# A change to a kernel

A Trainium2 kernel in raw Bass. Each change is traced through the code before it is run; then its result is given, and at the end why.

## The inputs

From the reference program:

~~~python
D_MODEL = 1024
BATCH = 1
SEQ = 512
DEPTH = 2
CHUNK = 64
N_META = 16
D_FF = 2816
N_BRANCH = 3
BRANCH_W = 512
RW_HEADS = 8
RW_HEAD = 64
RW_LORA_W = 64
RW_LORA_A = 64
RW_LORA_G = 128
RW_COLS = 3 * BRANCH_W + RW_LORA_W + RW_LORA_A + RW_LORA_G
RW_GN_EPS = 64e-5
ML_HEADS = 4
ML_HEAD = 128
ML_CONV = 4
ML_CHUNK = 64
ML_COLS = 4 * BRANCH_W + 2 * ML_HEADS
DSA_HEADS = 8
DSA_HEAD = 64
DSA_LATENT = 128
IDX_HEADS = 8
IDX_HEAD = 64
TOPK_MAX = 256
QBLOCK = 128
DSA_COLS = BRANCH_W + DSA_LATENT + IDX_HEADS * IDX_HEAD + IDX_HEAD + IDX_HEADS
GATE_COLS = N_BRANCH * D_MODEL
N_IN = RW_COLS + ML_COLS + DSA_COLS + GATE_COLS
NORM_EPS = 1e-6
kernel_name = "hybrid_rwkv7_mlstm_dsa_macaron_encoder"
_drawn_inputs = setup_inputs
def setup_inputs(seed: int = 0) -> dict:
    key = jax.random.key(seed)
    ks = iter(jax.random.split(key, 32))
    f32 = jnp.float32
    def nrm(shape, scale):
        return jax.random.normal(next(ks), shape, f32) * scale
    return {
        "x": nrm((BATCH, SEQ, D_MODEL), 1.0),
        "meta_tokens": nrm((N_META, D_MODEL), 1.0),
        "norm_gain": 1.0 + nrm((DEPTH, 6, D_MODEL), 0.02),
        "ffn_w_in": nrm((DEPTH, 2, D_MODEL, 2 * D_FF), D_MODEL ** -0.5),
        "ffn_w_out": nrm((DEPTH, 2, D_FF, D_MODEL), D_FF ** -0.5),
        "w_in": nrm((DEPTH, D_MODEL, N_IN), D_MODEL ** -0.5),
        "rw_mu": jax.random.uniform(next(ks), (DEPTH, RW_COLS), f32),
        "rw_w0": jnp.linspace(-6.5, -1.5, BRANCH_W, dtype=f32) + nrm((DEPTH, BRANCH_W), 0.1),
        "rw_w_up": nrm((DEPTH, RW_LORA_W, BRANCH_W), RW_LORA_W ** -0.5),
        "rw_a0": nrm((DEPTH, BRANCH_W), 0.1),
        "rw_a_up": nrm((DEPTH, RW_LORA_A, BRANCH_W), RW_LORA_A ** -0.5),
        "rw_g_up": nrm((DEPTH, RW_LORA_G, BRANCH_W), RW_LORA_G ** -0.5),
        "rw_k_k": 0.85 + nrm((DEPTH, BRANCH_W), 0.02),
        "rw_k_a": 1.0 + nrm((DEPTH, BRANCH_W), 0.02),
        "rw_r_k": nrm((DEPTH, RW_HEADS, RW_HEAD), 0.1),
        "rw_gn_gain": 1.0 + nrm((DEPTH, BRANCH_W), 0.02),
        "rw_gn_bias": nrm((DEPTH, BRANCH_W), 0.02),
        "ml_conv_w": nrm((DEPTH, ML_CONV, 2 * BRANCH_W), ML_CONV ** -0.5),
        "ml_conv_b": nrm((DEPTH, 2 * BRANCH_W), 0.02),
        "ml_i_bias": nrm((DEPTH, ML_HEADS), 0.1),
        "ml_f_bias": jnp.linspace(3.0, 6.0, ML_HEADS, dtype=f32) + nrm((DEPTH, ML_HEADS), 0.1),
        "ml_norm_gain": 1.0 + nrm((DEPTH, BRANCH_W), 0.02),
        "dsa_kv_norm": 1.0 + nrm((DEPTH, DSA_LATENT), 0.02),
        "dsa_w_uk": nrm((DEPTH, DSA_HEADS, DSA_HEAD, DSA_LATENT), DSA_HEAD ** -0.5),
        "dsa_w_uv": nrm((DEPTH, DSA_HEADS, DSA_LATENT, DSA_HEAD), DSA_LATENT ** -0.5),
        "w_branch": nrm((DEPTH, N_BRANCH, BRANCH_W, D_MODEL), BRANCH_W ** -0.5),
        "w_out": nrm((DEPTH, D_MODEL, D_MODEL), D_MODEL ** -0.5),
    }
def setup_inputs(seed=0):
    import zlib
    import numpy as np
    out = dict(_drawn_inputs(seed))
    spreads = {}
    factors = {'rw_k_k': 3.073,
     'rw_gn_gain': 2.938,
     'ml_conv_b': 2.812,
     'ml_i_bias': 64.0,
     'ml_norm_gain': 2.836,
     'dsa_kv_norm': 3.766}
    for name, (base, spread) in spreads.items():
        noise = np.random.default_rng([zlib.crc32(name.encode()), seed]).standard_normal(out[name].shape)
        drawn = base * np.exp(spread * noise) if base else spread * noise
        out[name] = __import__('jax').numpy.asarray(drawn.astype(out[name].dtype))
    for name, factor in factors.items():
        out[name] = (out[name] * factor).astype(out[name].dtype)
    return out
~~~

## The kernel

This version passes the check below. Parts that the changes do not touch are left out, as marked.

~~~python
import math
from contextlib import ExitStack
import numpy as np
import concourse.bass as bass
from concourse import mybir
F32 = mybir.dt.float32
F32R = mybir.dt.float32r
ALU = mybir.AluOpType
ACT = mybir.ActivationFunctionType
AX = mybir.AxisListType.X
ds = bass.ds
P = 128
D_MODEL, SEQ, N_META, DEPTH, D_FF = 1024, 512, 16, 2, 2816
T = SEQ + N_META
H2 = T // 2
KD = D_MODEL // P
KF = D_FF // P
BW = 512
RW_COLS, ML_COLS = 1792, 2056
C_IG = RW_COLS + 2048
C_DSA = RW_COLS + ML_COLS
C_KIDX = C_DSA + BW + P + 512
C_GATE = C_KIDX + 64 + 8
# ... lines 24 to 26 left out
CH = 16
GC = 3
NC = T // CH
NG = T // (CH * GC)
# ... lines 31 to 33 left out
G_NORM, G_CONVW, G_CONVB, G_MU, G_W0, G_A0, G_KK, G_KA, G_RK, G_GG, G_GB, G_MLN, G_KVN = (
    0, 48, 80, 88, 102, 106, 110, 114, 118, 122, 126, 130, 134)
G_END = 135
T_R, T_K, T_V, T_WA, T_G = 0, 4, 8, 12, 13
# ... lines 38 to 43 stand in the diff
    def __init__(self, t0):
        self.t0 = t0
        self.a, self.n = (2, H2) if t0 == 0 else (1, T - t0)
    def span(self, a):
        return slice(self.t0 + a * self.n, self.t0 + (a + 1) * self.n)
    def of(self, ap):
        return ap[:, self.t0:T].rearrange("p (a n) -> p a n", a=self.a)
WHOLE, TOKENS = Cut(0), Cut(N_META)
# ... lines 52 to 65 left out
def build_program(nc, x, meta_tokens, norm_gain, ffn_w_in, ffn_w_out, w_in, rw_mu, rw_w0, rw_w_up,
# ... lines 67 to 70 left out
    with ctx:
# ... lines 72 to 76 left out
        def S(name):
            if name not in named:
                if len(named) == len(signals):
                    signals.append(sem(f"signal{len(signals)}"))
                named[name] = signals[len(named)]
            return named[name]
        def sb(stack, name, shape, dt=F32, side="left"):
            names[name] = names.get(name, 0) + 1
            return stack.enter_context(nc.sbuf_tensor(f"{name}_{names[name]}", shape, dt, side=side))
        PS = ctx.enter_context(nc.psum_tensor("PS", [P, 8, 512], F32))
# ... lines 87 to 91 left out
        ident = sb(ctx, "ident", [P, P])
# ... lines 93 to 103 left out
        act_evac, dve_evac = sem("act_evac"), sem("dve_evac")
# ... lines 105 to 137 left out
        def halves(ap):
            return ap.rearrange("p (a n) -> p a n", a=2)
# ... lines 140 to 172 left out
        def phase_start(st):
            xt = sb(st, "xt", [P, 5, D_MODEL])
            firstp = Params(st)
            with nc.Block() as block:
                @block.sync
                def _(sp):
                    sp.dma_start(xt[0:N_META, 0, :], meta_tokens).then_inc(S("tokens_come0"), 16)
# ... lines 180 to 183 left out
                def _(g):
# ... lines 185 to 188 left out
                    g.sem_inc(S("ident"), 1)
# ... lines 190 to 215 left out
                def _(pe):
                    pe.wait_ge(S("ident"), 1)
# ... lines 218 to 239 left out
        class Lead:
# ... lines 241 to 247 left out
            def gain(self, k):
# ... lines 249 to 252 left out
            def scalar(self, act, between=None):
# ... lines 254 to 259 left out
                for k in range(KD):
                    act.wait_ge(S("h_new"), k + 1)
                    if self.later:
                        nc.scalar.activation(uh[:, k], h[:, k], ACT.Copy, scale=self.gain(k)).then_inc(S("u_high"), 1)
                    if k >= 2:
                        act.wait_ge(S("h_summed"), k - 1)
                    nc.scalar.activation(self.ring[k % 2], h[:, k], ACT.Square).then_inc(S("squares"), 1)
# ... lines 267 to 271 left out
                else:
                    self.root(act, 1)
                    for k in range(KD):
                        act.wait_ge(S("normed"), k + 1)
                        nc.scalar.activation(uh[:, k], self.ring[k % 4], ACT.Copy).then_inc(S("u_high"), 1)
# ... lines 277 to 309 left out
            def factor(self, v, own, x):
# ... lines 311 to 371 left out
        class Out:
# ... lines 373 to 378 left out
            def put(self, act, m, ready):
                cut = self.cut
                ps = PS[:, 2 * (m % 4):2 * (m % 4) + cut.a, 0:cut.n]
                act.wait_ge(self.done, ready)
# ... lines 383 to 386 left out
                nc.scalar.activation(cut.of(ssq[:, m % 2]), ps, ACT.Square).then_inc(S("out_squares"), 1)
# ... lines 388 to 399 left out
        def phase_ffn(hh, hl, l, which, pre, gain, cut):
            with ExitStack() as st:
# ... lines 402 to 415 left out
                with nc.Block() as block:
# ... lines 417 to 502 left out
                    def _(act):
                        def high(n, turn, r, nk):
# ... lines 505 to 507 left out
                            nc.scalar.activation(WH[:, r, 0:nk], W[:, r, 0:nk], ACT.Copy).then_inc(S("high"), 1)
                        def silu(i, j):
                            act.wait_ge(S("gate_out"), 2 * i + j + 1)
                            nc.scalar.activation(sg[:, j, cut.t0:T], sg[:, j, cut.t0:T], ACT.Silu).then_inc(act_evac, 1)
# ... lines 512 to 534 left out
                    def _(v):
# ... lines 536 to 538 left out
                        with v.Fori(0, NI) as i:
                            for j in range(2):
                                ps = lambda s: PS[:, 4 * j + 2 * s:4 * j + 2 * s + cut.a, 0:cut.n]
# ... lines 542 to 551 left out
                                v.wait_ge(act_evac, 2 * i + j + 1)
# ... lines 553 to 555 left out
                                part = lambda t: t[:, ds(2 * i + j, 1), cut.t0:T].rearrange("p a n -> p (a n)")
                                nc.vector.tensor_copy(part(hh), of_hid).then_inc(S("hidden_high"), 1)
# ... lines 558 to 565 left out
                            nextp.out(v, PS[:, 0])
            clear()
# ... lines 568 to 574 stand in the diff
            yl = sb(st, "y_low", [P, 4, T], F32R)
            part = sb(st, "part", [P, 2, T])
            gt = sb(st, "gt", [P, 4, T])
# ... lines 578 to 593 stand in the diff
                @block.sync
                def _(sp):
                    for u, (kind, s, m, k0) in enumerate(units):
# ... lines 597 to 611 left out
                def _(act):
                    def high(u):
                        act.wait_ge(landed[u % R], 16 * (u // R))
                        act.wait_ge(done, u - R + 1)
                        nc.scalar.activation(WH[:, u % R], W[:, u % R], ACT.Copy).then_inc(S("high"), 1)
                    def y_high(s):
                        if s:
# ... lines 619 to 628 stand in the diff
                        if R <= u < NU:
# ... lines 630 to 640 stand in the diff
                            out.put(act, m, u - R + 1)
                @block.tensor
                def _(pe):
# ... lines 644 to 650 stand in the diff
                            dst, x, high_, low_, nk = gate_ps(n), k0, uh, ul, KD
                        elif kind == "b":
                            if q >= 2:
                                pe.wait_ge(S("multiplied"), q - 1)
                            dst, x, high_, low_, nk = branch_ps(q), 0, yh, yl, 4
                        else:
                            if k0 == 0:
                                if m < 2:
                                    pe.wait_ge(act_evac, NG - 1 + m)
                                elif m < 4:
                                    pe.wait_ge(S("multiplied"), 3 * KD - 3 + m)
# ... lines 662 to 664 left out
                        for j in range(4):
                            if kind == "b" and m == 0:
                                pe.wait_ge(S("y_low"), 4 * s + j + 1)
                            if kind == "o" and m == 0:
                                pe.wait_ge(S("mixture"), k0 + j + 1)
# ... lines 670 to 673 left out
                        last.then_inc(done, 1)
# ... lines 675 to 678 left out
                def _(v):
                    own = Chain(v, dve_own)
                    tt = nc.vector.tensor_tensor
                    def y_low(s):
                        for k in range(4):
                            v.wait_ge(S("y_high"), 4 * s + k + 1)
                            tt(yl[:, k, cut.t0:T], y_of[s][:, k, cut.t0:T], yh[:, k, cut.t0:T].bitcast(F32), ALU.subtract).then_inc(S("y_low"), 1)
                    y_low(0)
                    out.gains(v)
                    for m in range(KD):
                        v.wait_ge(done, at_unit["b", 0, m, 0] + 1)
                        v.wait_ge(S("first_gate"), m + 1)
                        tt(cut.of(gates[:, m]), branch_ps(m), cut.of(gates[:, m]), ALU.mult).then_inc(S("multiplied"), 1)
# ... lines 692 to 702 stand in the diff
                            if s == 2:
                                own(nc.vector.tensor_copy(mh[:, m, cut.t0:T], x))
                                tt(ml[:, m, cut.t0:T], x, mh[:, m, cut.t0:T].bitcast(F32), ALU.subtract).then_inc(S("mixture"), 1)
# ... lines 706 to 733 left out
        def phase_rwkv(pj, pj_dsa, tok, y_of, l, st):
# ... lines 735 to 767 left out
            def put(act, i, ps):
                if i < nrw:
                    t = ORDER[i]
                    if i >= RAW:
                        act.wait_ge(S("mixed"), i - RAW + 1)
                    nc.scalar.activation(halves(raw[:, i % RAW]), ps, ACT.Copy)
                    return nc.scalar.activation(halves(pj[:, t]), ps, ACT.Copy, scale=omm[:, t:t + 1])
                t = i - nrw
                n = P if t < 9 else 80
                return nc.scalar.activation(halves(pj_dsa[0:n, t]), ps[0:n], ACT.Copy)
            columns = [((0, P * t, P),) for t in ORDER] + [((0, C_DSA + P * t, P),) for t in range(9)] + [
                ((0, C_KIDX, 72), (72, C_IG, 8))]
            dense = Dense(early, w_in[ds(l, 1)].rearrange("a (k p) n -> p (a k) n", p=P), columns, put, (4, 6), True)
            small = pj_dsa[:, 9]
            slot = lambda i: PS[:, 2 * (i % 2):2 * (i % 2) + 2, 0:H2]
            with nc.Block() as block:
                @block.sync
                def _(sp):
                    for u in range(dense.RING):
# ... lines 787 to 789 left out
                    for u in range(dense.RING, dense.units):
                        dense.load(sp, u)
                    sp.wait_ge(S("small_turned"), 1)
                    sp.dma_start(small[64:P], small[0:64]).then_inc(loaded2, 16)
# ... lines 794 to 802 left out
                def _(v):
# ... lines 804 to 809 left out
                    def mix(i):
                        t = ORDER[i]
                        v.wait_ge(S("d_out"), i + 1)
# ... lines 813 to 861 left out
                def _(act):
# ... lines 863 to 878 left out
                    nc.scalar.activation(th[0:64], pj[0:64, T_WA], ACT.Tanh).then_inc(S("th"), 1)
# ... lines 880 to 919 left out
                def _(pe):
# ... lines 921 to 962 left out
                    pe.wait_ge(S("d_out"), dense.tiles)
# ... lines 964 to 991 left out
            flat = lambda t: t.rearrange("p a n -> p (a n)")
# ... lines 993 to 995 left out
            with nc.Block() as block:
                @block.vector
                def _(v):
                    own = Chain(v, dve_own)
                    tt = nc.vector.tensor_tensor
                    def add_inputs(p, c):
# ... lines 1002 to 1004 left out
                        tt(state[:], sps, nn[:, c], ALU.add).then_inc(S("state"), 1)
                    nc.vector.memset(state[:], 0.0).then_inc(S("state"), 1)
                    for g in range(NG):
# ... lines 1008 to 1028 left out
                        tt(za[:], zps, zb[:], ALU.add).then_inc(S("powers"), 1)
                        v.wait_ge(S("last_factor"), g + 1)
                        tt(zb[:], zps, za[:], ALU.add).then_inc(S("inverse"), 1)
# ... lines 1032 to 1184 left out
            with nc.Block() as block:
# ... lines 1186 to 1189 left out
                def _(v):
# ... lines 1191 to 1209 left out
                    def gated(m):
                        v.wait_ge(S("joined"), m + 1)
                        v.wait_ge(S("gates"), m + 1)
# ... lines 1213 to 1244 left out
                def _(pe):
# ... lines 1246 to 1268 left out
                    def gates(m):
# ... lines 1270 to 1292 left out
        class Dense:
            UK, RING = 4, 3
# ... lines 1295 to 1323 left out
            def load(self, sp, u):
                r = u % self.RING
                if u >= self.RING:
                    sp.wait_ge(S("d_split"), u - self.RING + 1)
                if u >= self.units:
                    sp.dma_start(self.W[:, r], self.ahead[u - self.units]).then_inc(landed[r], 16)
                    return
                t, k0 = self.order[u]
# ... lines 1332 to 1334 left out
            def high(self, act, u):
                r = u % self.RING
                act.wait_ge(landed[r], self.arrivals[u])
                if u >= self.RING:
                    act.wait_ge(S("d_unit"), u - self.RING + 1)
                nc.scalar.activation(self.WH[:, r], self.W[:, r], ACT.Copy).then_inc(S("d_high"), 1)
# ... lines 1341 to 1345 left out
            def lows(self, g, count):
                while self.lowered < min(self.units, count):
                    self.low(g, self.lowered)
                    self.lowered += 1
# ... lines 1350 to 1369 left out
            def blocks(self, pe, n):
                for i in range(self.given, self.given + n):
                    u = i // self.UK
                    t, k0 = self.order[u]
                    if i % self.UK == 0:
                        pe.wait_ge(S("d_split"), u + 1)
                        if k0 == 0 and self.freed[t]:
                            pe.wait_ge(S("d_out"), self.freed[t])
                    self.product(u, i % self.UK)
                self.given += n
            def after(self, act, given, whole=True, upto=None):
                while whole and KD * (self.emptied + 1) <= given:
                    t = self.emptied
                    act.wait_ge(S("d_unit"), self.per * (t + 1))
                    bank = self.bank[t]
                    self.put(act, t, PS[:, bank:bank + self.cut.a, 0:self.cut.n]).then_inc(S("d_out"), 1)
                    self.emptied += 1
# ... lines 1387 to 1393 stand in the diff
            wuk = sb(st, "wuk", [P, 4, P])
            wuv = sb(st, "wuv", [P, H, 64])
# ... lines 1396 to 1401 left out
            lg = sb(st, "lg", [P, 3, T])
            pt = sb(st, "pt", [P, 2, 5, P])
            stat = sb(st, "stat", [P, 3, 4])
            sq = lg[:, 2]
# ... lines 1406 to 1424 stand in the diff
            with nc.Block() as block:
                @block.sync
                def _(sp):
# ... lines 1428 to 1431 left out
                    sp.dma_start(wuv[:], dsa_w_uv[ds(l, 1)].rearrange("o h c d -> c (o h) d")).then_inc(loaded, 16)
# ... lines 1433 to 1435 left out
                def _(pe):
                    def index(j, hd):
                        t0, n = QT[j + 1]
                        s, b, q = j * H + hd, 64 * (hd % 2), hd % 2
                        if hd >= 2:
                            pe.wait_ge(S("relu"), s - 1)
                        elif j:
                            pe.wait_ge(S("logits_out"), (j - 1) * H + 7 + hd)
                        for k0, k1 in spans(t0 + n):
                            last = nc.tensor.matmul(flat(2 * q)[0:n, k0:k1], pj[b:b + 64, QI + hd // 2, t0:t0 + n],
                                                    pj[b:b + 64, KI, k0:k1], start=True, stop=True)
                        last.then_inc(S("index"), 1)
                    def logits(j, hd):
                        t0, n = QT[j]
                        e, q = j * H + hd, hd % 2
                        if hd < 2 and j + 1 < NQ:
                            pe.wait_ge(S("relu"), j * H + 7 + hd)
                        elif e >= 2:
                            pe.wait_ge(S("logits_out"), e - 1)
                        for k0, k1 in spans(t0 + n):
                            last = nc.tensor.matmul(flat(2 * q)[0:n, k0:k1], qlat[:, hd, t0:t0 + n],
                                                    pj[:, CKV, k0:k1], start=True, stop=True)
                        last.then_inc(S("logits"), 1)
                    def turn(j, hd):
                        n = QT[j][1]
                        e = j * H + hd
# ... lines 1462 to 1469 stand in the diff
                            last = nc.tensor.transpose(dst, lg[0:n, e % 3, k0:k0 + kn], ident[0:n, 0:n])
                        last.then_inc(S("probs_turned"), 1)
                    def values(j, a):
# ... lines 1473 to 1477 left out
                        for m in range(j + 1):
                            k0, kn = QT[m]
# ... lines 1480 to 1486 left out
                    for a in range(2):
                        last = nc.tensor.matmul(PS[:, a, 0:H2], ones[:], sq[:, a * H2:(a + 1) * H2],
# ... lines 1489 to 1491 left out
                    for hd in range(H):
                        b, m = 64 * (hd % 2), hd % 2 + 1
                        if hd >= 2:
                            pe.wait_ge(S("qlat"), hd - 1)
                        for a in range(2):
                            last = nc.tensor.matmul(PS[:, 2 * m + a, 0:H2], wuk[b:b + 64, hd // 2],
                                                    pj[b:b + 64, Q0 + hd // 2, a * H2:(a + 1) * H2],
                                                    start=True, stop=True)
                        last.then_inc(S("qlat_made"), 1)
                    dense.blocks(pe, START[0])
                    pe.wait_ge(S("ckv"), 1)
                    pe.wait_ge(S("qlat"), H)
                    for j, (t0, n) in enumerate(QT):
                        nc.tensor.matmul(PS[0:n, j], pj[:, CKV, t0:t0 + n], wuv[:].rearrange("p a d -> p (a d)"),
                                         start=True, stop=True).then_inc(S("vh_made"), 1)
                    pe.wait_ge(S("vh"), 4)
                    index(0, 0)
                    index(0, 1)
                    dense.blocks(pe, START[1])
                    for j, (t0, n) in enumerate(QT):
# ... lines 1512 to 1521 stand in the diff
                            before, between = share(j * H + hd)
                            what = ahead(j, hd + 2)
                            if what:
                                (logits if what[0] == "logits" else index)(*what[1:])
                            dense.blocks(pe, before)
# ... lines 1527 to 1531 left out
                def _(act):
                    def relus(j, hd):
                        s, q = j * H + hd, hd % 2
                        n1, nk1 = QT[j + 1][1], sum(QT[j + 1])
                        act.wait_ge(S("index"), s + 1)
# ... lines 1537 to 1566 left out
                    def values_out(j, a):
                        t0, n = QT[j]
                        act.wait_ge(S("value_made"), j * H // 2 + a + 1)
                        nc.scalar.activation(y_of[2][:, a, t0:t0 + n], PS[:, 5, 0:n], ACT.Copy).then_inc(S("y"), 1)
                    nc.scalar.activation(sq, ckv, ACT.Square).then_inc(S("ckv_squares"), 1)
# ... lines 1572 to 1581 left out
                    for j, (t0, n) in enumerate(QT):
                        if j + 1 < NQ:
                            if j == 0:
                                relus(0, 0)
                                relus(0, 1)
                                dense.after(act, START[0] + START[1])
# ... lines 1588 to 1590 left out
                                values_out(j - 1, H // 2 - 1)
                            else:
# ... lines 1593 to 1598 stand in the diff
                        for hd in range(H):
                            if hd + 1 < H:
                                exponentials(j, hd + 1)
                            if j + 1 < NQ:
# ... lines 1603 to 1611 left out
                def _(v):
# ... lines 1613 to 1636 left out
                    nc.vector.scalar_tensor_tensor(out=ckv, in0=ckv, scalar=prm[:, G_KVN:G_KVN + 1], in1=rs[:],
                                                   op0=ALU.mult, op1=ALU.mult).then_inc(S("ckv"), 1)
# ... lines 1639 to 1641 left out
                    own(nc.vector.memset(bias[:, 0, 0:N_META], 0.0))
# ... lines 1643 to 1645 left out
                    dense.lows(v, dense.RING + START[0] // dense.UK)
                    for j, (t0, n) in enumerate(QT):
# ... lines 1648 to 1653 stand in the diff
                            q = e % 3
                            v.wait_ge(S("logits"), e + 1)
                            if e >= 3:
                                v.wait_ge(S("probs_turned"), e - 2)
                            own(nc.vector.tensor_tensor_reduce(
                                out=lg[0:n, q, 0:nk], in0=flat(2 * (hd % 2))[0:n, 0:nk], in1=bias[0:n, j % 2, 0:nk],
# ... lines 1660 to 1665 left out
                        for hd in range(H):
# ... lines 1667 to 1676 left out
                                                        ALU.mult).then_inc(S("probs"), 1)
                            if hd + 2 < H:
# ... lines 1679 to 1694 stand in the diff
            msum = sb(st, "msum", [4, T])
            weights = sb(st, "weights", [P, T])
# ... lines 1697 to 1705 left out
            den, floor = (sb(st, n, [P, 4 * len(ST_)]) for n in ("den", "floor"))
            hq = cv[:, MQ:MQ + 4]
# ... lines 1708 to 1716 stand in the diff
            given = [sum(START) + sum(PER_STEP[0:e + 1]) for e in range(len(steps))]
            assert given[-1] == KD * dense.tiles
# ... lines 1719 to 1729 left out
            with nc.Block() as block:
# ... lines 1731 to 1737 left out
                def _(pe):
# ... lines 1739 to 1749 left out
                    def values(e):
# ... lines 1751 to 1753 left out
                        if i == 0 and hd == 1:
                            pe.wait_ge(S("d_out"), dense.tiles)
# ... lines 1756 to 1777 left out
                    def spread_factor(hd):
                        pe.wait_ge(S("factor"), hd + 1)
# ... lines 1780 to 1784 left out
                    for g in range(2):
                        for j, (t0, n) in enumerate(QT):
                            b, c = (1, 0) if j == 4 else (0, t0)
                            last = nc.tensor.transpose(PS[0:4, 2 * g + b, c:c + n], tok[0:n, j, 8 + 4 * g:12 + 4 * g],
                                                       ident[0:n, 0:n])
                    last.then_inc(S("gates_turned"), 1)
                    for j, (t0, n) in enumerate(ST_):
                        if j >= 2:
# ... lines 1793 to 1799 stand in the diff
                    dense.blocks(pe, START[0] - KD)
                    pe.wait_ge(S("a"), 1)
                    for j, (t0, n) in enumerate(ST_):
                        last = nc.tensor.transpose(PS[0:n, 0, 4 * j:4 * j + 4], tmp4[:, t0:t0 + n], ident[0:4, 0:4])
                    last.then_inc(S("a_turned"), 1)
                    dense.blocks(pe, START[1])
# ... lines 1806 to 1825 left out
                    for e, (hd, i) in enumerate(steps):
                        if e == 0:
                            pe.wait_ge(S("d_out"), 6)
# ... lines 1829 to 1856 left out
                def _(v):
                    own = Chain(v, dve_own)
                    tt = nc.vector.tensor_tensor
# ... lines 1860 to 1938 left out
                    def factor(hd):
                        r = rq[:, hd::4]
                        tt(r, r, den[:, hd::4], ALU.mult).then_inc(S("factor"), 1)
# ... lines 1942 to 1987 left out
                def _(act):
                    own = Chain(act, act_own)
                    def v_out(j):
                        n = ST_[j][1]
                        act.wait_ge(S("v_turned"), j + 1)
                        nc.scalar.activation(vt[0:n, j], PS[0:n, 4 + j % 2, :], ACT.Copy).then_inc(S("v_out"), 1)
# ... lines 1994 to 2009 left out
                    nc.scalar.activation(pj[:, MO:MO + 4], pj[:, MO:MO + 4], ACT.Sigmoid).then_inc(S("o_gate"), 1)
# ... lines 2011 to 2015 left out
                    for hd in range(H):
                        act.wait_ge(S("spread"), hd + 1)
                        nc.scalar.activation(halves(nmb[:, hd]), pair(SPREAD[hd]), ACT.Copy).then_inc(S("spread_out"), 1)
# ... lines 2019 to 2024 left out
                    def sums_out(hd):
                        act.wait_ge(S("summed"), NS * (hd + 1))
                        nc.scalar.activation(hy[:, hd], shifted(out_bank(hd)), ACT.Copy).then_inc(S("sums_out"), 1)
# ... lines 2028 to 2033 left out
                    for e, (hd, i) in enumerate(steps):
# ... lines 2035 to 2038 left out
                        if i == 1:
# ... lines 2040 to 2042 left out
                            nc.scalar.activation(weights[:], ss[:, (e - 1) % 2], ACT.Copy).then_inc(S("weights"), 1)
# ... lines 2044 to 2057 left out
        for l in range(DEPTH):
            after = WHOLE if l + 1 < DEPTH else TOKENS
            def ffn(which, gain, cut):
                with ExitStack() as st:
                    hh = sb(st, "hidden_high", [P, KF, T], F32R)
                    hl = sb(st, "hidden_low", [P, KF, T], F32R)
                    phase_ffn(hh, hl, l, which, G_NORM + KD * 4 * which, gain, cut)
            ffn(0, G_NORM + KD, WHOLE)
            with ExitStack() as outer:
                y_dsa = sb(outer, "y_dsa", [P, 4, T])
                y_of = (fo[:, 0:4], fo[:, 4:8], y_dsa[:])
                tok = sb(outer, "tok", [P, 5, 16], side="right")
                with ExitStack() as late:
                    with ExitStack() as front:
                        pj_dsa = sb(front, "pj_dsa", [P, 10, T])
                        with ExitStack() as st:
# ... lines 2074 to 2088 stand in the diff
                    debug(nc, "y_dsa", y_dsa, l)
# ... lines 2090 to 2096 stand in the diff
        run(phase_end)
_INS = ["x", "meta_tokens", "norm_gain", "ffn_w_in", "ffn_w_out", "w_in", "rw_mu", "rw_w0", "rw_w_up", "rw_a0",
        "rw_a_up", "rw_g_up", "rw_k_k", "rw_k_a", "rw_r_k", "rw_gn_gain", "rw_gn_bias", "ml_conv_w", "ml_conv_b",
# ... lines 2100 to 2113 left out
~~~

## The check

Each version is built for the chip and then run in the instruction-level simulator with its race detector on. The run must end, and the outputs must be finite and agree with the reference within bounds. A version can fail by a data race, a semaphore race, a deadlock, NaN or inf, wrong values, a read of memory that it has not written, or a refusal by the build. The simulator fills memory that was never written with NaN and refuses most reads of bytes that still belong to an earlier tile. The race detector takes semaphore waits and drains, with what follows from them, as order. Queue order serves between TensorE's matmuls and transposes, except in the row-tile case below; on another engine it does not order a compute instruction's write after an earlier compute instruction's read, whatever the distance. It also counts as data races, when nothing orders them, two engines on one PSUM bank and 32-partition quadrant, reads included; two matmuls from different row tiles of one tiling mode into one bank and quadrant; and two Pool instructions in which different Q7 cores both read or both write the same 16 partitions, the cores being counted from each operand's start partition. A wait on an engine's compute instruction covers its earlier compute instructions. Most reads of SBUF or PSUM bytes last written under another tensor's name are refused, padding included.

## Change 1, to the kernel above

~~~diff
--- before.py
+++ after.py
@@ -38,6 +38,7 @@
 T_MQ, T_MK, T_MV, T_MO = 14, 18, 22, 26
 T_DQ, T_CKV, T_QI = 30, 34, 35
 NPROJ = 39
+EARLY = 4
 QT = [(0, N_META)] + [(N_META + P * j, P) for j in range(SEQ // P)]
 ST_ = [(s, min(P, T - s)) for s in range(0, T, P)]
 class Cut:
@@ -568,7 +569,7 @@
         def branch_blocks(l):
             wb = w_branch[ds(l, 1)].rearrange("a g (k p) n -> p (a g k) n", p=P)
             return [wb[:, 0:4, m * P:(m + 1) * P] for m in range(KD)]
-        def phase_merge(gates, y_of, mh, ml, ring, l, gain, cut, st):
+        def phase_merge(gates, vg, y_of, mh, ml, ring, l, gain, cut, st):
             R = 4
             W, WH, WL = ring
             yh = sb(st, "y_high", [P, 4, T], F32R)
@@ -578,16 +579,19 @@
             wv = w_in[ds(l, 1)].rearrange("a (k p) n -> p (a k) n", p=P)
             wo = w_out[ds(l, 1)].rearrange("a (k p) n -> p (a k) n", p=P)
             wb = w_branch[ds(l, 1)].rearrange("a g (k p) n -> p (a g k) n", p=P)
+            made = lambda s, m: (s - 1) * KD + m - EARLY
             units = [("b", 0, m, 0) for m in range(KD)]
             for s in (1, 2):
                 for m in range(KD):
-                    units += [("g", s, m, 0), ("g", s, m, 4), ("b", s, m, 0)]
+                    if made(s, m) >= 0:
+                        units += [("g", s, m, 0), ("g", s, m, 4)]
+                    units += [("b", s, m, 0)]
             units += [("o", 0, m, k0) for m in range(KD) for k0 in (0, 4)]
             NU = len(units)
             at_unit = {u: i for i, u in enumerate(units)}
             gate_ps = lambda n: PS[:, 2 * (n % 2):2 * (n % 2) + cut.a, 0:cut.n]
             branch_ps = lambda q: PS[:, 4 + 2 * (q % 2):4 + 2 * (q % 2) + cut.a, 0:cut.n]
-            NG = 2 * KD
+            NG = 2 * KD - EARLY
             done = S("unit_done")
             out = Out(st, gain, 1.0, done, cut)
             with nc.Block() as block:
@@ -619,10 +623,11 @@
                             act.wait_ge(done, at_unit["b", s - 1, KD - 1, 0] + 1)
                         for k in range(4):
                             nc.scalar.activation(yh[:, k, cut.t0:T], y_of[s][:, k, cut.t0:T], ACT.Copy).then_inc(S("y_high"), 1)
-                    def gate(n):
-                        act.wait_ge(done, at_unit["g", 1 + n // KD, n % KD, 4] + 1)
+                    def gate(s, m):
+                        n = made(s, m)
+                        act.wait_ge(done, at_unit["g", s, m, 4] + 1)
                         if n >= 4:
-                            act.wait_ge(S("multiplied"), KD + n - 3)
+                            act.wait_ge(S("multiplied"), s * KD + m - 3)
                         nc.scalar.activation(cut.of(gt[:, n % 4]), gate_ps(n), ACT.Sigmoid).then_inc(act_evac, 1)
                     y_high(0)
                     for u in range(NU + R):
@@ -630,11 +635,14 @@
                             high(u)
                         if u < KD:
                             nc.scalar.activation(gates[:, u, cut.t0:T], gates[:, u, cut.t0:T], ACT.Sigmoid).then_inc(S("first_gate"), 1)
+                        elif u < KD + EARLY:
+                            x = vg[:, u - KD, cut.t0:T]
+                            nc.scalar.activation(x, x, ACT.Sigmoid).then_inc(S("first_gate"), 1)
                         if u < R:
                             continue
                         kind, s, m, k0 = units[u - R]
                         if kind == "g" and k0:
-                            gate((s - 1) * KD + m)
+                            gate(s, m)
                         if kind == "b" and m == KD - 1 and s < 2:
                             y_high(s + 1)
                         if kind == "o" and k0:
@@ -644,7 +652,7 @@
                     for u, (kind, s, m, k0) in enumerate(units):
                         if u >= R:
                             pe.wait_ge(S("split"), u - R + 1)
-                        n, q = (s - 1) * KD + m, s * KD + m
+                        n, q = made(s, m), s * KD + m
                         if kind == "g":
                             if k0 == 0 and n >= 2:
                                 pe.wait_ge(act_evac, n - 1)
@@ -692,11 +700,15 @@
                     for s in (1, 2):
                         y_low(s)
                         for m in range(KD):
-                            n, q = (s - 1) * KD + m, s * KD + m
+                            n, q = made(s, m), s * KD + m
                             x = gates[:, m, cut.t0:T]
                             v.wait_ge(done, at_unit["b", s, m, 0] + 1)
-                            v.wait_ge(act_evac, n + 1)
-                            tt(cut.of(part[:, q % 2]), branch_ps(q), cut.of(gt[:, n % 4]), ALU.mult
+                            if n >= 0:
+                                v.wait_ge(act_evac, n + 1)
+                            else:
+                                v.wait_ge(S("first_gate"), KD + m + 1)
+                            factor = gt[:, n % 4] if n >= 0 else vg[:, m]
+                            tt(cut.of(part[:, q % 2]), branch_ps(q), cut.of(factor), ALU.mult
                                ).then_inc(S("multiplied"), 1)
                             v.wait_ge(S("multiplied"), q + 1)
                             own(tt(x, x, part[:, q % 2, cut.t0:T], ALU.add))
@@ -1387,7 +1399,7 @@
                 while self.split < min(upto or self.all_units, given // self.UK + self.RING):
                     self.high(act, self.split)
                     self.split += 1
-        def phase_dsa(pj, tok, pj_ml, y_of, l, st):
+        def phase_dsa(pj, tok, of_ml, y_of, l, st):
             H = 8
             Q0, CKV, QI, KI = 0, 4, 5, 9
             qlat = sb(st, "qlat", [P, H, T])
@@ -1406,19 +1418,23 @@
             flat = lambda b: PS[:, b:b + 2].rearrange("p a n -> p (a n)")
             ckv = pj[:, CKV]
             NQ = len(QT)
-            put = lambda act, t, ps: nc.scalar.activation(halves(pj_ml[:, t]), ps, ACT.Copy)
+            put = lambda act, t, ps: nc.scalar.activation(
+                halves(of_ml[t] if t < 16 else pj[:, Q0 + t - 16]), ps, ACT.Copy)
             dense = Dense(st, w_in[ds(l, 1)].rearrange("a (k p) n -> p (a k) n", p=P),
-                          [((0, RW_COLS + P * t, P),) for t in range(16)], put, (6,))
+                          [((0, RW_COLS + P * t, P),) for t in range(16)] +
+                          [((0, C_GATE + P * t, P),) for t in range(EARLY)], put, (6,))
             START = (8, 4, 4)
+            TURN = (0, 8, 8, 8, 0)
             TWO, THREE = ((2, 2), (2, 2)), ((1, 2), (1, 2), (1, 1))
-            PER_STEP = (TWO + THREE + TWO + TWO + THREE + TWO + TWO) * 2 + ((0, 0),) * H
+            PER_STEP = (THREE + THREE + TWO) * NQ
             share = lambda e: PER_STEP[e]
-            given_after = [sum(START) + sum(sum(share(i)) for i in range(e + 1)) for e in range(NQ * H)]
-            assert given_after[-1] == 16 * KD
+            given_after = [sum(START) + sum(TURN[0:e // H + 1]) + sum(sum(share(i)) for i in range(e + 1))
+                           for e in range(NQ * H)]
+            assert given_after[-1] == dense.tiles * KD
             def spans(nk):
                 return ((0, min(nk, 512)),) + (((512, nk),) if nk > 512 else ())
             def meta(j):
-                return PS[0:N_META, 6, 0:P] if j == NQ - 1 else PS[0:N_META, 4, 3 * P:4 * P]
+                return PS[0:N_META, 5, P:2 * P] if j == NQ - 1 else PS[0:N_META, 4, 3 * P:4 * P]
             def ahead(j, hd):
                 return ("logits", j, hd) if hd < H else ("index", j + 1, hd - H) if j + 2 < NQ else (
                     "logits", j + 1, hd - H) if j + 1 < NQ else None
@@ -1462,8 +1478,6 @@
                         pe.wait_ge(S("probs"), e + 1)
                         if e >= 1:
                             pe.wait_ge(S("probs_turned_out"), e)
-                        if hd == 0 and j == NQ - 1:
-                            pe.wait_ge(S("d_out"), dense.tiles)
                         for m in range(j + 1):
                             k0, kn = QT[m]
                             dst = meta(j)[:, 0:n] if m == 0 else PS[0:kn, 4, (m - 1) * P:(m - 1) * P + n]
@@ -1512,10 +1526,12 @@
                         if j + 1 < NQ:
                             index(j, 2)
                             index(j, 3)
-                            if j == 0:
-                                dense.blocks(pe, START[2])
-                            for hd in range(4, H):
-                                index(j, hd)
+                            dense.blocks(pe, TURN[j] // 2 if j else START[2])
+                            index(j, 4)
+                            index(j, 5)
+                            dense.blocks(pe, TURN[j] // 2)
+                            index(j, 6)
+                            index(j, 7)
                             logits(j, 0)
                             logits(j, 1)
                         for hd in range(H):
@@ -1593,6 +1609,8 @@
                                 dense.after(act, sum(START))
                             for hd in range(4, H):
                                 relus(j, hd)
+                            if j:
+                                dense.after(act, given_after[j * H - 1] + TURN[j])
                         else:
                             values_out(j - 1, H // 2 - 1)
                         exponentials(j, 0)
@@ -1648,6 +1666,8 @@
                         nk = t0 + n
                         more = j + 1 < NQ
                         if more:
+                            if j:
+                                dense.lows(v, dense.RING + given_after[j * H - 1] // dense.UK)
                             scores(j + 1)
                         def maxima(hd):
                             e = j * H + hd
@@ -1679,16 +1699,16 @@
                                 maxima(hd + 2)
                             if more:
                                 select(j + 1)
-                            dense.lows(v, dense.RING + (given_after[e - 1] if e else sum(START)) // dense.UK)
+                            dense.lows(v, dense.RING + (given_after[e - 1] + (TURN[j] if hd == 0 else 0) if e else sum(START)) // dense.UK)
                         if more:
                             nk1 = sum(QT[j + 1])
                             b1 = bias[:, (j + 1) % 2]
                             own(nc.vector.tensor_scalar(b1[:, 0:nk1], score[:, 0:nk1], TAKEN, NEG,
                                                         ALU.not_equal, ALU.mult))
                             own(nc.vector.memset(b1[0:64, nk1 - 64:nk1], NEG))
-        def phase_mlstm(pj, tok, gates, y_of, ring, l, cut, st):
+        def phase_mlstm(pj, vg, tok, gates, y_of, ring, l, cut, st):
             H = 4
-            MQ, MK, MV, MO = 0, 4, 8, 12
+            MQ, MK, MO = 0, 4, 8
             NS = len(ST_)
             cv = sb(st, "cv", [P, 8, T])
             vt = sb(st, "vt", [P, NS, BW])
@@ -1708,9 +1728,10 @@
             rq = sb(st, "ml_rq", [P, 4 * len(ST_)])
             flat = lambda b: PS[:, b:b + 2].rearrange("p a n -> p (a n)")
             hy = y_of[1]
-            put = lambda act, t, ps: nc.scalar.activation(cut.of(gates[:, t]), ps, ACT.Copy)
+            put = lambda act, t, ps: nc.scalar.activation(
+                cut.of(gates[:, EARLY + t] if t < KD - EARLY else vg[:, t - (KD - EARLY)]), ps, ACT.Copy)
             dense = Dense(st, w_in[ds(l, 1)].rearrange("a (k p) n -> p (a k) n", p=P),
-                          [((0, C_GATE + P * t, P),) for t in range(KD)], put, (6, 2, 6, 2, 6, 2, 6, 6), ring=ring, ahead=branch_blocks(l)[0:4], cut=cut)
+                          [((0, C_GATE + P * (EARLY + t), P),) for t in range(KD)], put, (6, 2, 6, 2, 6, 2, 6, 6), ring=ring, ahead=branch_blocks(l)[0:4], cut=cut)
             steps = [(hd, i) for hd in range(H) for i in range(NS)]
             START = (16, 6, 34)
             PER_STEP = (2, 2, 2, 1, 1) + (0,) * (len(steps) - NS)
@@ -1793,7 +1814,7 @@
                             pe.wait_ge(S("v_out"), j - 1)
                         for m in range(4):
                             last = nc.tensor.transpose(PS[0:n, 4 + j % 2, m * P:(m + 1) * P],
-                                                       pj[:, MV + m, t0:t0 + n], ident[:])
+                                                       vg[:, m, t0:t0 + n], ident[:])
                         last.then_inc(S("v_turned"), 1)
                     dense.blocks(pe, KD)
                     pe.wait_ge(S("gates_in"), 2)
@@ -2074,15 +2095,18 @@
                             pj = sb(st, "pj_rw", [P, 14, T])
                             phase_rwkv(pj, pj_dsa, tok, y_of, l, st)
                             clear()
-                        pj_ml = sb(late, "pj_ml", [P, 16, T], side="right")
+                        vg = sb(outer, "vg", [P, EARLY, T], side="right")
+                        pj_ml = sb(late, "pj_ml", [P, 12, T], side="right")
+                        of_ml = ([pj_ml[:, t] for t in range(8)] + [vg[:, t] for t in range(4)] +
+                                 [pj_ml[:, 8 + t] for t in range(4)])
                         with ExitStack() as st:
-                            phase_dsa(pj_dsa, tok, pj_ml, y_of, l, st)
+                            phase_dsa(pj_dsa, tok, of_ml, y_of, l, st)
                         clear()
+                    gates = sb(outer, "gates", [P, KD, T])
                     ring = tuple(sb(outer, n, [P, 4, 4, P], dt)
                                  for n, dt in (("W", F32), ("W_high", F32R), ("W_low", F32R)))
-                    gates = sb(outer, "gates", [P, KD, T])
                     with ExitStack() as st:
-                        phase_mlstm(pj_ml, tok, gates, y_of, ring, l, after, st)
+                        phase_mlstm(pj_ml, vg, tok, gates, y_of, ring, l, after, st)
                     clear()
                 if debug is not None:
                     debug(nc, "fo", fo, l)
@@ -2090,7 +2114,7 @@
                 mh = sb(outer, "mixed_high", [P, KD, T], F32R)
                 ml = sb(outer, "mixed_low", [P, KD, T], F32R)
                 with ExitStack() as st:
-                    phase_merge(gates, y_of, mh, ml, ring, l, G_NORM + 3 * KD, after, st)
+                    phase_merge(gates, vg, y_of, mh, ml, ring, l, G_NORM + 3 * KD, after, st)
                 clear()
             ffn(1, G_NORM + 5 * KD, after)
         run(phase_post_norm)
~~~

### Trace

1. The hunks in order.
 - Hunk 1 adds `EARLY = 4`.
 - The `phase_merge` hunks take `vg`, define `made(s, m) = (s-1)*8 + m - 4`, drop the "g" units of s=1, m=0..3, set `NG` to 12, and retarget the waits on `act_evac`, `multiplied` and `first_gate`.
 - The `phase_dsa` hunks send dense tiles 0..15 to `of_ml` and tiles 16..19 to `pj[:, Q0 + t - 16]`. They also change `PER_STEP`, add `TURN`, move `meta(4)` from bank 6 to bank 5 columns 128:256, drop a `d_out` wait, and add `after`/`lows` calls.
 - The `phase_mlstm` hunks read v from `vg`, set MO to 8, and send gate tiles 4..7 to `gates[:, 4..7]` and tiles 8..11 to `vg`.
 - The driver hunk allocates `vg` (right, outer), a 12-row `pj_ml`, and `gates` before `ring` instead of after it.

2. Merge counts. `made(1,0) = -4`, `made(1,3) = -1`, `made(1,4) = 0`, `made(2,7) = 11`, so 12 gates are produced, matching `NG = 12`. For n=4 (s=2, m=0... check: `made(2,0) = 4`) the gate waits `multiplied >= 2*8 + 0 - 3 = 13`. The previous user of `gt[:, 0]` is n=0, which is s=1, m=4, q=12, the 13th multiply. The slot is free. For n=11, `multiplied >= 20` covers q=19 (s=2, m=3, n=7), the earlier user of slot 3. That closes.

3. Merge PSUM. `gate_ps(n)` alternates on n; the PE waits `act_evac >= n - 1`, so n=2 waits for gate 0. For the "o" units, m=0 waits `act_evac >= NG - 1 = 11` and m=1 waits 12. Banks 0 and 2 were last used by n=10 and n=11, so the parity still matches. The "b" waits on q are untouched.

4. Early factors in merge. The `first_gate` loop gives 8 increments on `gates`, then 4 on `vg` for u=8..11, placed one per u. DVE waits `first_gate >= KD + m + 1`, that is 9..12 for s=1, m=0..3. Each covers its own `vg[:, m]`. Could ACT reach u=11 only after something that needs those products? At u=11, ACT's `put`/`gate` work concerns `units[7]`, a "b" unit of s=0, and `y_high(1)` waits only for that unit. PE's units 0..7 depend on `multiplied` q-1 for s=0, which needs at most the first six `first_gate` values. No cycle appears.

5. DSA block totals. `THREE` gives 3+3+2 = 8 and `TWO` gives 4+4 = 8, so one j holds 8 entries and 24 blocks; five give 120. `sum(START)` is 16 and `sum(TURN)` is 24, total 160 = 20*8. The assert holds. `PER_STEP` has 40 entries, as many as NQ*H.

6. DSA turn blocks. At j=0 PE gives `START[2]` = 4 and then `TURN[0]//2 = 0`; at j=1..3 it gives 4 and 4. ACT's added `dense.after(act, given_after[j*H - 1] + TURN[j])` counts the same blocks: j=1 gives 16+24+8 = 48. `relus(j, 4..7)` come before that `after`, while PE places four blocks before index(j,4). Those four blocks need splits: the look-ahead of RING=3 units beyond what was given (40/4 + 3 = 13 units) covers units 10 and 11. A tile boundary can ask for `d_out` of the previous tile: 40 blocks is exactly five tiles, so the first turn block needs tile 4 emptied, and the earlier `after` at e=7 with 40 given would empty it. Its exact call is among the lines left out, so it is taken as unproven but consistent.

7. `meta(4)` in bank 5. Does PE's transpose into `PS[0:16, 5, 128:256]` meet ACT's `values_out` reading `PS[:, 5, 0:n]`? This is one bank and one quadrant, so distinct columns give no protection: the PSUM page of the Trainium skill says pairs on one bank and quadrant collide whatever the columns. For hd=0, `turn` waits `probs`, which needs `exponentials(4, 0)`, and ACT runs `values_out(3, 3)` before that; ordered. For hd 1..7 the order rests on `probs_turned_out` and on where `values` and `values_out` stand, in lines left out. This stays a possibility only. The removed `d_out` wait protected bank 6, which meta no longer uses.

8. Writes to `pj_dsa[:, 0..3]`. Tiles 16..19 are evacuated onto rows that held Q. PE reads `pj[b:b+64, Q0 + hd // 2]` in the qlat matmuls, before any dense block. The put waits `d_unit`, raised by a later TensorE instruction, which covers the earlier reads. No overwrite hazard.

9. mLSTM. `of_ml` puts q and k in `pj_ml[:, 0..7]`, v in `vg`, and o in `pj_ml[:, 8..11]`, matching MQ=0, MK=4, MO=8 and `vg[:, m, t0:t0 + n]`. Dense tiles 4..7 overwrite `vg`; their puts wait `d_unit` of blocks issued after all v transposes, so those reads are covered. `vg` is then gate tiles 8..11, that is s=1, m=0..3, as merge expects.

10. Who writes `gates[:, 0..3]`? In mLSTM, `put` writes `cut.of(gates[:, EARLY + t] if t < KD - EARLY else vg[...])`. For t=0..3 that is `gates[:, 4..7]`; for t=4..7 it is `vg[:, 0..3]`. None of the eight tiles touches `gates[:, 0..3]`. Gate columns 0..3 were produced only in DSA, by `halves(... pj[:, Q0 + t - 16])`, where `pj` is `pj_dsa`.

11. Does any instruction move them? The diff adds no copy from `pj_dsa` to `gates`. The driver explains the design: `pj_dsa` is the first left allocation of `front`, after `y_dsa`. Once `front` closes, `gates` becomes the first left allocation of `outer`. `gates` therefore starts at the same address, `[P, 8, T]` over `[P, 10, T]`, with equal row stride. That is why `gates` moved ahead of `ring`. Rows 0..3 hold the right numbers physically.

12. Is that inheritance accepted? Each `sb` call creates a differently named tensor, `pj_dsa_n` and `gates_n`. In merge, `nc.scalar.activation(gates[:, u, cut.t0:T], gates[:, u, cut.t0:T], ACT.Sigmoid)` at u=0 reads `gates[:, 0]`, last written as `pj_dsa[:, 0]`. The check refuses most reads of bytes last written under another tensor's name. The read happens in layer 0 on every schedule.

13. Space. DSA and mLSTM trade 16 rows for 12+4. Merge grows by 4*528*4 = 8448 bytes of `vg`; the total cannot be formed from the printed lines. The right-hand stack releases `pj_ml` before `vg`, in order.

14. Weighing. The certain fault is the read of `gates[:, 0..3]` in the first merge, which relies on bytes left under the name `pj_dsa`. The bank 5 sharing in DSA would come earlier but is only possible, resting on unseen lines. The forecast is a refusal of that first sigmoid's read, as bytes still belonging to an earlier tensor.

Verdict before the run: it reads memory that it has not written, or goes out of bounds (chance of passing: 5 in 100).

### Result

The version failed with a data race.

~~~text
PsumBankConflict: PSUM bank conflict (core 0): Activation READ(PS) and the earlier PE WRITE(PS) both use PSUM bank 5, partitions 0-31, and nothing orders them: the earlier instruction is PE instruction #7978 and engine Activation is only synchronized with PE instructions through #7969.
Prior Instruction I-9757 :  PE Matmult wait:S[signal16]>=34 out=[dt.float32@PS_set+2688:[[4096, 16], [1, 128]]] in=[dt.float32@ident_1_set:[[128, 128], [1, 128]], dt.float32@lg_1_set+528:[[1584, 128], [1, 16]]] start_tensor_calc=True stop_tensor_calc=True is_transpose=True tile_size=(128, 32) tile_position=(0, 0) 
Current Instruction I-10505 : ACT Activation wait:S[signal17]>=17 out=[dt.float32@y_dsa_1_set+400:[[2112, 128], [1, 128]]] in=[dt.float32@PS_set+2560:[[4096, 128], [1, 128]], 0, 1, 0] func=ActivationFunctionType.Copy  update:S[signal18]++1
~~~

## Trying a fix

Step 7 left this pair open. PE #7978 writes at 2688 = 5*512 + 128, which is `meta(4)`; its source row 1 and wait of 34 give e = 34, head 2. The Activation copy to y_dsa+400 waits for 17: `values_out(4, 0)`, reading bank 5 from 2560. `turn` waits for `probs` and `probs_turned_out`, neither of which covers that read. Moving `meta` to bank 5 set it off; bank 6 now serves dense tiles to the end. Before head hd of j = 4, 16 + hd // 2 = e // 2 values outputs must have left, so `turn` needs `S("y")` at that count, at every head. Step 10 to 12's separate fault is mended too: tiles 16 to 19 go through the free, long-lived `y_of[1]` and are copied into `gates` by name.

~~~diff
--- before.py
+++ after.py
@@ -1420,5 +1420,5 @@
             NQ = len(QT)
             put = lambda act, t, ps: nc.scalar.activation(
-                halves(of_ml[t] if t < 16 else pj[:, Q0 + t - 16]), ps, ACT.Copy)
+                halves(of_ml[t] if t < 16 else y_of[1][:, t - 16]), ps, ACT.Copy)
             dense = Dense(st, w_in[ds(l, 1)].rearrange("a (k p) n -> p (a k) n", p=P),
                           [((0, RW_COLS + P * t, P),) for t in range(16)] +
@@ -1479,4 +1479,6 @@
                         if e >= 1:
                             pe.wait_ge(S("probs_turned_out"), e)
+                        if j == NQ - 1:
+                            pe.wait_ge(S("y"), e // 2)
                         for m in range(j + 1):
                             k0, kn = QT[m]
@@ -2009,4 +2011,5 @@
                 def _(act):
                     own = Chain(act, act_own)
+                    own(nc.scalar.activation(gates[:, 0:EARLY], y_of[1], ACT.Copy))
                     def v_out(j):
                         n = ST_[j][1]
~~~

The PE now waits for the bank 5 read before each later meta transpose. The message shows Activation needing only PE #7969 there, before #7978, so the wait should not deadlock. No tensor grows. The copy precedes Activation's writes to `hy` and gives `gates[:, 0:4]` its own name. Risks are a left-out scratch use of `y_of[1]`, another increment of `y`, and a further fault hidden later in the DSA or merge phases. Chance of passing: 72 in 100.

The patched version passed the check.

The run confirms that the three hunks together pass; it tests none alone, and it was not run on a chip. The `y` wait cures the bank 5 race. "at every head" is too wide: heads 2, 4 and 6 need it. It also holds back the bank 4 transposes of those heads, which do not need it. That `y_of[1]` is "free" was guessed from left-out lines. Its added copy gives up inheriting `gates[:, 0..3]` in place.

## Why change 1 failed

Before the change, the last meta transposes used bank 6, away from the bank 5 that `values_out` reads; the wait for `d_out` guarded bank 6 against the dense tiles only. The change put them into bank 5 with no wait for that read. The PSUM page of the Trainium skill decides the case: a TensorE write and a ScalarE read on one bank and quadrant collide even at disjoint columns. If the two overlap on a chip, it raises `PSUM_COLLISION` and the read mostly returns wrong data. The overlap itself is not run there.

The trace in hindsight. Step 7 found the place and the bank rule, then let it go: "This stays a possibility only." All of `turn`'s waits are printed, and none names `y`, so only an order carried through `probs`, `probs_turned_out` or a wait that PE passed earlier could cover the read. With two heads per `a`, hd = 2 against `values_out(4, 0)` was the pair to name; whether those waits carry the order depends on left-out lines, and the message shows that they do not. The step also counts hd = 1 among the open heads, but it is no danger, since only `values_out(3, 3)` precedes it and the wait for `probs` at hd = 0 covers that.

Step 14 therefore ranked the pair too low, although it is met first.

The second fault, in steps 10 to 12, was `gates[:, 0..3]` last written under the name `pj_dsa`. No run reached it: the failing version stopped earlier, and the patched version writes those rows under the name `gates` with a copy in mLSTM.

To carry over. When a change moves a PSUM tile into another bank, list every engine that touches that bank and quadrant, at any columns, and require an order against each access by another engine, by a wait on its completion or by waits that carry it; a wait on the moved tile's own evacuation covers the neighbour's access only if that evacuation is ordered after it.
